# A change to a kernel

A Trainium2 kernel in Tile. Each change is traced through the code before it is run; then its result is given, and at the end why.

## The inputs

From the reference program:

~~~python
D_MODEL = 1024
BATCH = 1
SEQ = 1024
DEPTH = 1
N_MEM = 256
ATTN_HEADS = 8
ATTN_HEAD_DIM = D_MODEL // 16
DILATED_PATTERNS = ((128, 1), (512, 4), (2048, 16))
RET_HEADS = 4
RET_QK_DIM = D_MODEL // 16
RET_V_DIM = D_MODEL // 8
RET_CHUNK = 128
RET_BASE_EXP = 5
ATTN_WIDTH = ATTN_HEADS * ATTN_HEAD_DIM
RET_QK_WIDTH = RET_HEADS * RET_QK_DIM
RET_V_WIDTH = RET_HEADS * RET_V_DIM
MIX_WIDTH = ATTN_WIDTH + RET_V_WIDTH
IN_PROJ_COLS = 3 * ATTN_WIDTH + 2 * RET_QK_WIDTH + 2 * RET_V_WIDTH
MEM_HEADS = 4
MEM_HEAD_DIM = D_MODEL // MEM_HEADS
N_GROUPS = 4
EXPERTS_PER_GROUP = 8
N_EXPERTS = N_GROUPS * EXPERTS_PER_GROUP
EXPERT_TOP_K = 2
EXPERT_FF = D_MODEL // 2
MOE_BLOCK = 128
NORM_EPS = 1e-6
GN_EPS = 1e-5
NEG_INF = -1e30
kernel_name = 'hybrid_dilated_retention_hmoe_encoder'
~~~

The reference program's inputs, by name, type and shape:

~~~text
x: float32 [1, 1024, 1024]
mem: float32 [1, 256, 1024]
norm_mix_w: float32 [1, 1024]
w_in: float32 [1, 1024, 3072]
attn_q_norm_w: float32 [1, 64]
attn_k_norm_w: float32 [1, 64]
ret_decay_f: float32 [1, 4]
ret_decay_b: float32 [1, 4]
ret_gn_w: float32 [1, 512]
w_out: float32 [1, 1024, 1024]
norm_mem_w: float32 [1, 1024]
norm_memkv_w: float32 [1, 1024]
w_mq: float32 [1, 1024, 1024]
w_mkv: float32 [1, 1024, 2048]
mem_q_norm_w: float32 [1, 256]
mem_k_norm_w: float32 [1, 256]
w_mo: float32 [1, 1024, 1024]
norm_moe_w: float32 [1, 1024]
w_group: float32 [1, 1024, 4]
w_router: float32 [1, 4, 1024, 8]
w_exp_gate: float32 [1, 32, 1024, 512]
w_exp_up: float32 [1, 32, 1024, 512]
w_exp_down: float32 [1, 32, 512, 1024]
~~~

## The kernel

This version passes the check below. Parts that the changes do not touch are left out, as marked.

~~~python
import math
from contextlib import ExitStack
import concourse.bass as bass
import concourse.tile as tile
from concourse import mybir
from concourse.bass import ds
from concourse.masks import make_identity
from concourse._compat import with_exitstack
F32 = mybir.dt.float32
F32R = mybir.dt.float32r
BF16 = mybir.dt.bfloat16
I32 = mybir.dt.int32
AF = mybir.ActivationFunctionType
OP = mybir.AluOpType
AX = mybir.AxisListType.X
PSUM = bass.MemoryType.PSUM
DRAM = bass.MemoryType.DRAM
P = 128
S = 1024
D = 1024
NT = S // P
KD = D // P
NMEM = 256
NEXP = 32
# ... lines 25 to 31 left out
PADJ = 16
# ... lines 33 to 60 left out
):
# ... lines 62 to 64 left out
        if dbg is not None and name in dbg:
            nc.sync.dma_start(dbg[name], ap)
    consts = ctx.enter_context(tc.tile_pool(name="consts", bufs=1, reuse_waits="tile"))
    cur = {}
    def sm():
        return cur["small"]
# ... lines 71 to 75 left out
    def bank(tag, bufs, name):
        return cur["psum"].tile([P, 512], F32, tag=tag, bufs=bufs, name=name)
# ... lines 78 to 87 left out
        act.activation(hi, src, AF.Identity, scale=scale)
        dve.scalar_tensor_tensor(lo, src, scale, hi.bitcast(F32), op0=OP.mult, op1=OP.subtract)
    def mm3(ps, ah, al, bh, bl, first, last, **kw):
        pe.matmul(ps, ah, bh, start=first, stop=False, **kw)
        pe.matmul(ps, al, bh, start=False, stop=False, **kw)
        pe.matmul(ps, ah, bl, start=False, stop=last, **kw)
# ... lines 94 to 113 left out
        def __init__(self, src, pool_, name, scale=None):
# ... lines 115 to 156 left out
    lg = consts.tile([P, 8], F32, name="lg")
    with ExitStack() as c1:
# ... lines 159 to 161 left out
        st = c1.enter_context(tc.tile_pool(name="p1st", bufs=2, reuse_waits="tile"))
        cx = c1.enter_context(ExitStack())
        sx = cx.enter_context(tc.tile_pool(name="p1x", bufs=2, side="right", reuse_waits="tile"))
        hTh = big.tile([P, KD, S], F32R, name="hTh")
        hTl = big.tile([P, KD, S], F32R, name="hTl")
        def load_x(u):
            xt = sx.tile([P, D], F32, tag="xt", bufs=3, name=f"xt{u}")
            nc.sync.dma_start(xt, x[u * P:(u + 1) * P, :])
            return xt
        def norm_a(u):
            xt = xts.pop(u) if u in xts else load_x(u)
# ... lines 173 to 175 left out
            rs = sm().tile([P, 1], F32, tag="rs", name=f"rs{u}")
            rsqrt(rs, ss, 1, 1.0 / D, NORM_EPS, "n1")
            xn = sx.tile([P, D], F32, tag="xn", name=f"xn{u}")
            dve.tensor_scalar(xn, xt, rs, None, op0=OP.mult)
            xts["n", u] = xn
        def norm_t(u):
            xn = xts.pop(("n", u))
# ... lines 183 to 188 left out
        def proj(ps, u, w):
            us = slice(u * P, (u + 1) * P)
# ... lines 191 to 208 left out
        Wkv.scale = col_weight(memkvw, KD, "kvw_t")
# ... lines 210 to 212 left out
        def unit_qk(c, u):
# ... lines 214 to 216 left out
            def chain():
# ... lines 218 to 221 left out
                rs = sm().tile([P, 8], F32, tag="rsq", name=f"rsq{c}_{u}")
# ... lines 223 to 225 left out
            def tail():
                pt = bank("tr", 3, f"tq{c}_{u}")
# ... lines 228 to 231 left out
                us = slice(u * P, u * P + P)
# ... lines 233 to 246 left out
        def unit_rqk(c, j):
# ... lines 248 to 269 left out
            def tail():
                if not isk:
                    return
                pt = bank("tr", 3, f"tkd{f}{half}")
# ... lines 274 to 333 left out
        def attn_consts():
            tmpA, tmpF, tmpK = [st.tile([P, 512], F32, tag="po", bufs=3, name=n)[:, 0:384] for n in ("tmpA", "tmpF", "tmpK")]
            tmpI, four = tmpF.bitcast(I32), tmpK.bitcast(I32)
            for r in range(4):
                pool.iota(tmpI[32 * r:32 * r + 32, :256].rearrange("p (k r x) -> p k r x", k=2, r=4),
                          pattern=[[128, 2], [1, 4], [4, 32]], base=-64 - r, channel_multiplier=-4)
# ... lines 340 to 371 left out
        def decay_tables():
# ... lines 373 to 376 left out
            pool.iota(iti.rearrange("p (k r x) -> p k r x", k=2, r=4), pattern=[[128, 2], [1, 4], [4, 32]], base=0,
                      channel_multiplier=0)
# ... lines 379 to 442 left out
    def load_head(hd, pl, pair):
# ... lines 444 to 452 left out
        for i in range(2):
            nc.sync.dma_start(H.kd[i].bitcast(F32), kd_s[i][:, hc].rearrange("(t p) c -> p t c", p=P))
            for r in range(4):
                base = rv_s[i][256 * r:256 * r + 32, hc]
# ... lines 457 to 465 left out
        H.kv, H.W, H.py, H.sq = [None] * 4, {}, {}, {}
# ... lines 467 to 473 left out
    with ExitStack() as c2:
# ... lines 475 to 512 left out
        def v_loads_A(hp):
            for i in range(2):
                for r in range(4):
                    base = v_s[i][r, 0:32, 192 * hp:192 * hp + 192]
                    src = bass.AP(tensor=base.tensor, offset=base.offset, ap=[[768, 32], [32 * 768, 9], [1, 192]])
                    nc.sync.dma_start(vA[i][32 * r:32 * r + 32].bitcast(F32), src)
        def v_loads_B(hp):
            for i in range(2):
                for r in range(4):
                    base = v_s[i][r, PADJ:PADJ + P, 192 * hp:192 * hp + 192]
# ... lines 523 to 619 left out
        def factors_1(pr):
# ... lines 621 to 630 left out
            dve.tensor_tensor(pr.ee, n[:, None, :].to_broadcast([P, 2, 16]), pr.nn, OP.subtract)
        def factors_2(pr):
            act.activation(pr.ee, pr.ee, AF.Exp)
        def factors_3(pr):
# ... lines 635 to 640 left out
            dve.tensor_tensor(t, ee, d[:, None, :].to_broadcast([P, 2, 16]), OP.mult)
# ... lines 642 to 644 left out
        def factors_5(pr):
            pr.fT = bank("x", 1, f"rt{pr.hp}")
# ... lines 647 to 650 left out
        def scale(pr, kind, b):
            hp, t = pr.hp, pr.o["t" + kind]
            tv = t.rearrange("p (t r y) -> p t r y", t=NT, r=4) if kind == "A" else t.rearrange("p (r t y) -> p t r y", t=NT, r=4)
            ps = bank("x", 1, f"R{kind}{hp}{b}")
# ... lines 655 to 658 left out
        def finish(pr):
            hp, tA, tB = pr.hp, pr.o["tA"], pr.o["tB"]
            pool.tensor_tensor(tB.rearrange("p (r t y) -> p r t y", r=4, t=NT),
                               tA.rearrange("p (t r y) -> p r t y", r=4, t=NT),
                               tB.rearrange("p (r t y) -> p r t y", r=4, t=NT), OP.add)
# ... lines 664 to 670 left out
        at = {10: [lambda: Hs.append(load_head(0, r0, wraw_pair))]}
        def plan(n, f):
            at.setdefault(n, []).append(f)
        for hp in range(4):
# ... lines 675 to 687 left out
            for i, (kind, b) in enumerate((("A", 0), ("A", 1), ("B", 0), ("B", 1))):
                plan(n + 25 + i, lambda hp=hp, kind=kind, b=b: scale(pairs[hp], kind, b))
# ... lines 690 to 718 left out
    with ExitStack() as c3:
        open_psum(c3, "ps3")
        rc = c3.enter_context(tc.tile_pool(name="rcon", bufs=1, reuse_waits="tile"))
# ... lines 722 to 724 left out
        ones1 = rc.tile([P, 1], F32, name="ones1")
        dve.memset(ones1, 1.0)
        it = rc.tile([P, 2, 256], I32, name="it")
        dpos = rc.tile([P, 2, 256], F32, name="dpos")
        dneg = rc.tile([P, 2, 256], F32, name="dneg")
        for r in range(4):
            for ps_ in range(2):
                pool.iota(it[32 * r:32 * r + 32, ps_].rearrange("p (k r x) -> p k r x", k=2, r=4),
                          pattern=[[128, 2], [1, 4], [4, 32]], base=-128 * ps_ - r, channel_multiplier=-4)
# ... lines 734 to 736 left out
        g256 = rc.tile([P, 4], F32, name="g256")
        for f in range(2):
            rows = slice(64 * f, 64 * f + 64)
            act.activation(g256[rows], lg[rows, 4 * f:4 * f + 4], AF.Exp, scale=256.0)
        F_, B_ = slice(0, 64), slice(64, 128)
        def decay_of(H):
            dve.tensor_scalar(H.Dt, dpos, lg[:, H.hd:H.hd + 1], None, op0=OP.mult)
            dve.scalar_tensor_tensor(H.Dt, dneg, lg[:, 4 + H.hd:5 + H.hd], H.Dt, op0=OP.mult, op1=OP.add)
            act.activation(H.Dt, H.Dt, AF.Exp)
        def chunk_sum(H, c):
            ps = bank("tr", 2, f"kv{H.hd}{c}")
# ... lines 748 to 769 left out
        def ret_scores(H, c):
            hd = H.hd
            cc = slice(256 * c, 256 * c + 256)
            ps = bank("sc", 2, f"rs{hd}{c}")
            for par in range(2):
                kc = slice(256 * c + P * par, 256 * c + P * par + P)
                for j in range(2):
                    pe.matmul(ps[:, 256 * par:256 * par + 256], H.KS[:, kc], H.QQ[j][:, cc], start=j == 0, stop=j == 1)
# ... lines 778 to 782 left out
        def ret_low(H, c):
            w, wh = H.W[c]
            wl = rw.tile([P, 512], F32R, tag="wl", bufs=3, name=f"wl{H.hd}{c}")
            dve.tensor_tensor(wl, w, wh.bitcast(F32), OP.subtract)
            H.W[c] = wh, wl
        def ret_out(H, c):
            hd = H.hd
            hf, ci = divmod(c, 2)
            if ci == 0:
                H.py[hf] = bank("o", 3, f"py{hd}{hf}")
            if c == 0:
                H.yo = rw.tile([P, S], F32, tag="yo", name=f"yo_{hd}")
            cc = slice(256 * c, 256 * c + 256)
            (Sh, Sl), (wh, wl), v, qd = H.S[c], H.W.pop(c), H.v, H.qd
            dst = H.py[hf][:, 256 * ci:256 * ci + 256]
            ops = [(Sh, qd[0][:, cc]), (Sl, qd[0][:, cc]), (Sh, qd[1][:, cc])]
            for par in range(2):
                t = 2 * c + par
                pc = slice(256 * par, 256 * par + 256)
# ... lines 802 to 805 left out
        def ret_gate(H, hf):
# ... lines 807 to 809 left out
            hs = slice(512 * hf, 512 * hf + 512)
            dve.scalar_tensor_tensor(H.yo[:, hs], H.py[hf], gn[:, hd:hd + 1], H.gt[:, hs], op0=OP.mult, op1=OP.mult)
        def ret_var(H, hf):
            if hf == 0:
                H.pv = bank("va", 1, f"pv{H.hd}")
# ... lines 815 to 817 left out
        def ret_rstd(H):
            H.rs = sm().tile([P, NT], F32, tag="grs", name=f"grs{H.hd}")
            rsqrt(H.rs, H.pv[:, 0:NT], NT, 1.0 / P, GN_EPS, "gn")
        def ret_rows(H):
            ps = bank("tr", 2, f"grt{H.hd}")
            pe.transpose(ps[0:NT, 0:P], H.rs, ident)
            H.rT = sm().tile([NT, P], F32, tag="rT", name=f"grT{H.hd}")
            dve.tensor_copy(H.rT, ps[0:NT, 0:P])
        def ret_norm(H):
            hd = H.hd
            ro = rw.tile([P, S], F32, tag="ro", bufs=1, name=f"ro{hd}")
            rov = ro.rearrange("p (r t y) -> p t r y", t=NT, r=4)
            for hf in range(2):
                psR = bank("sc", 2, f"gR{hd}{hf}")
                for i in range(4):
                    c = 4 * hf + i
                    pe.matmul(psR[:, i * P:i * P + P], ident[0:NT, c:c + 1].to_broadcast([NT, P]), H.rT,
# ... lines 835 to 897 left out
    with ExitStack() as c4:
# ... lines 899 to 901 left out
        st = c4.enter_context(tc.tile_pool(name="p4st", bufs=3, reuse_waits="tile"))
        mixh = big.tile([P, KD, S], F32R, name="mixh")
        mixl = big.tile([P, KD, S], F32R, name="mixl")
        Wo.pool = whl
        for k in range(KD):
# ... lines 907 to 912 left out
        for s_ in range(16):
            c, u = divmod(s_, 8)
            us, ccol = slice(u * P, u * P + P), slice(512 * c, 512 * c + 512)
            xt = st.tile([P, 512], F32, tag="xr", name=f"xr{c}_{u}")
            nc.sync.dma_start(xt, x[us, ccol])
            ps = bank("mm", 4, f"po{c}_{u}")
            for k in range(KD):
                wh, wl = Wo.w[c][k]
                mm3(ps, mixh[:, k, us], mixl[:, k, us], wh, wl, k == 0, k == KD - 1)
# ... lines 922 to 925 left out
            dve.tensor_tensor(xt, ps, xt, OP.add)
            nc.sync.dma_start(x1_s[us, ccol], xt)
# ... lines 928 to 930 left out
    prob_s = scratch.tile([S, D], F32, name="prob_s")
    h3_s = scratch.tile([S, D], F32, name="h3_s")
    list_s = scratch.tile([NEXP * CAP, 2], F32, name="list_s")
    xlist_s = scratch.tile([NX * P, 2], F32, name="xlist_s")
    mp = ctx.enter_context(tc.tile_pool(name="moeper", bufs=1, reuse_waits="tile"))
    lists = mp.tile([P, NEXP, 2], F32, name="lists")
    idx = mp.tile([P, NEXP], I32, name="idx")
    masks = mp.tile([P, NT, 2, NEXP], F32, name="masks")
    ranks = mp.tile([P, NT, NEXP], F32, name="ranks")
    ents = mp.tile([P, NT, 2, 2], F32, name="ents")
# ... lines 941 to 944 left out
    with ExitStack() as c5:
        cv = c5.enter_context(ExitStack())
        ck = c5.enter_context(ExitStack())
        vper = cv.enter_context(tc.tile_pool(name="p5v", bufs=1, side="right", reuse_waits="tile"))
        kper = ck.enter_context(tc.tile_pool(name="p5k", bufs=1, side="right", reuse_waits="tile"))
        kT = [kper.tile([P, 8, NMEM], F32R, name=f"kT{i}") for i in range(2)]
        vT = [vper.tile([P, 8, NMEM], F32R, name=f"vT{i}") for i in range(2)]
        def row_norm(st, xt, xn, name):
            ss = sm().tile([P, 1], F32, tag="ss", name=name + "ss")
            act.activation(xn, xt, AF.Square, accum_out=ss)
            rs = sm().tile([P, 1], F32, tag="rs", name=name + "rs")
            rsqrt(rs, ss, 1, 1.0 / D, NORM_EPS, "n1")
            return rs
        def norm_rows(st, xt, name):
            xn = st.tile([P, D], F32, tag="xn", bufs=2, name=name + "xn")
# ... lines 960 to 969 stand in the diff
            return res
        def split_T(hi, lo, banks):
            for kk, ps in enumerate(banks):
                split(hi[:, 4 * kk:4 * kk + 4], lo[:, 4 * kk:4 * kk + 4], ps.rearrange("p (k t) -> p k t", k=4))
        def head_norm(st, ps, name):
            psv = ps.rearrange("p (h d) -> p h d", h=2)
            sq = st.tile([P, 512], F32, tag="sq", bufs=1, name=name + "sq")
            act.activation(sq, ps, AF.Square)
            ss = sm().tile([P, 2], F32, tag="ssm", name=name + "ss")
            dve.tensor_reduce(ss, sq.rearrange("p (h d) -> p h d", h=2), axis=AX, op=OP.add)
            rs = sm().tile([P, 2], F32, tag="rsm", name=name + "rs")
            rsqrt(rs, ss, 2, 1.0 / 256, NORM_EPS, "nm")
            kn = st.tile([P, 512], F32, tag="kn", bufs=2, name=name + "kn")
            dve.tensor_tensor(kn.rearrange("p (h d) -> p h d", h=2), psv, rs[:, :, None].to_broadcast([P, 2, 256]),
                              OP.mult)
            return kn
        def four_T(kn, name):
            pt = bank("tr", 3, name)
            for i in range(4):
                pe.transpose(pt[:, i * P:i * P + P], kn[:, i * P:i * P + P], ident)
            return pt
        with ExitStack() as c7:
            open_psum(c7, "ps7")
            wqp = c7.enter_context(tc.tile_pool(name="p7w", bufs=8, reuse_waits="tile"))
            mw_t = col_weight(memw, KD, "mw_t")
            Wq = Weights(w_mq, wqp, "wq", mw_t)
            with ExitStack() as c6:
                big = c6.enter_context(tc.tile_pool(name="p6big", bufs=1, reuse_waits="tile"))
                whl = c6.enter_context(tc.tile_pool(name="p6whl", bufs=4, reuse_waits="tile"))
                st = c6.enter_context(tc.tile_pool(name="p6st", bufs=2, reuse_waits="tile"))
# ... lines 1000 to 1003 left out
                memh = big.tile([P, KD, NMEM], F32R, name="memh")
                meml = big.tile([P, KD, NMEM], F32R, name="meml")
                xns = []
                for m in range(2):
                    xt = st.tile([P, D], F32, tag="xt", name=f"mt{m}")
                    nc.sync.dma_start(xt, mem[m * P:m * P + P, :])
                    xns.append(norm_rows(st, xt, f"mem{m}"))
                for i in range(2):
                    Wkv.split(0, i)
                for m in range(2):
                    ms = slice(m * P, m * P + P)
                    split_T(memh[:, :, ms], meml[:, :, ms], rows_T(xns[m], f"mem{m}"))
                for i in range(2, 4):
                    Wkv.split(0, i)
                def unit_key(c, m):
                    ms = slice(m * P, m * P + P)
                    ps = bank("mm", 3, f"mk{c}{m}")
                    kn = []
                    def main():
                        for k in range(KD):
                            wh, wl = Wkv.w[c][k]
                            mm3(ps, memh[:, k, ms], meml[:, k, ms], wh, wl, k == 0, k == KD - 1)
# ... lines 1026 to 1033 left out
                def unit_value(c, f2):
                    ps = bank("mm", 3, f"mv{c}{f2}")
                    def main():
                        for fi in range(2):
                            f = 2 * f2 + fi
                            fs = slice(f * P, f * P + P)
                            for k in range(KD):
                                wh, wl = Wkv.w[c][k]
                                mm3(ps[:, 256 * fi:256 * fi + 256], wh[:, fs], wl[:, fs], memh[:, k], meml[:, k],
                                    k == 0, k == KD - 1)
                    def chain():
                        f0 = 4 * (c - 2) + 2 * f2
# ... lines 1046 to 1066 left out
            st = c7.enter_context(tc.tile_pool(name="p7st", bufs=2, reuse_waits="tile"))
            Wm = Weights(w_mo, None, "wm")
            X, HH, QQ_, QP, SP_, PR, KN = {}, {}, {}, {}, {}, {}, {}
            def x1_load(u):
                X[u] = st.tile([P, D], F32, tag="xt", name=f"x1t{u}")
                nc.sync.dma_start(X[u], x1_s[u * P:u * P + P, :])
            def q_feat(u, banks):
                HH[u] = [st.tile([P, KD, P], F32R, tag=f"hh{i}", name=f"hh{i}_{u}") for i in range(2)]
                split_T(HH[u][0], HH[u][1], banks)
            def q_proj(u, c):
                ps = QP[u, c] = bank("mm", 3, f"mq{u}{c}")
                for k in range(KD):
                    wh, wl = Wq.w[c][k]
                    mm3(ps, HH[u][0][:, k], HH[u][1][:, k], wh, wl, k == 0, k == KD - 1)
            def q_norm(u, c):
                KN[u, c] = head_norm(st, QP.pop((u, c)), f"mq{u}{c}")
            def q_T(u, c):
                return four_T(KN.pop((u, c)), f"mqt{u}{c}")
            def q_split(u, c, pt):
                QQ_[u, c] = [st.tile([P, 4, P], F32R, tag=f"qT{i}", name=f"qT{i}_{u}{c}") for i in range(2)]
                split(QQ_[u, c][0], QQ_[u, c][1], pt.rearrange("p (f t) -> p f t", f=4))
            def m_scores(u, c):
                sp = SP_[u, c] = bank("sc", 2, f"ms{u}{c}")
                qh, ql = QQ_.pop((u, c))
# ... lines 1091 to 1095 left out
            def m_softmax(u, c):
                sp = SP_.pop((u, c))
                if c == 0:
                    PR[u] = st.tile([P, 4, NMEM], F32, tag="prob", name=f"prob{u}")
                prob = PR[u]
                mx = sm().tile([P, 2], F32, tag="mmx", name=f"mmx{u}{c}")
                dve.tensor_reduce(mx, sp.rearrange("p (h m) -> p h m", h=2), axis=AX, op=OP.max)
                dve.tensor_scalar(mx, mx, -1.0, None, op0=OP.mult)
                den = sm().tile([P, 2], F32, tag="mden", name=f"mden{u}{c}")
                for h in range(2):
                    act.activation(prob[:, 2 * c + h], sp[:, 256 * h:256 * h + 256], AF.Exp, bias=mx[:, h:h + 1],
                                   accum_out=den[:, h:h + 1])
                dve.reciprocal(den, den)
                dve.tensor_tensor(prob[:, 2 * c:2 * c + 2], prob[:, 2 * c:2 * c + 2],
                                  den[:, :, None].to_broadcast([P, 2, NMEM]), OP.mult)
                if c == 1:
                    nc.sync.dma_start(prob_s[u * P:u * P + P, :], PR.pop(u).rearrange("p h m -> p (h m)"))
            x1_load(0)
            x1_load(1)
            XN = {0: norm_rows(st, X.pop(0), "c0")}
            q_feat(0, rows_T(XN.pop(0), "c0"))
            XN[1] = norm_rows(st, X.pop(1), "c1")
            for u in range(NT + 1):
                if u < NT - 2:
                    x1_load(u + 2)
                tb = rows_T(XN.pop(u + 1), f"c{u + 1}") if u + 1 < NT else None
                if u < NT:
# ... lines 1123 to 1125 left out
                if tb:
                    q_feat(u + 1, tb)
                if u > 0:
                    m_scores(u - 1, 0)
                    pt = q_T(u - 1, 1)
                if u < NT:
                    q_proj(u, 1)
                if u > 0:
                    q_split(u - 1, 1, pt)
                if u < NT:
# ... lines 1136 to 1138 left out
                if u + 2 < NT:
                    XN[u + 2] = norm_rows(st, X.pop(u + 2), f"c{u + 2}")
                if u > 0:
                    m_scores(u - 1, 1)
                if u < NT:
# ... lines 1144 to 1169 left out
                nc.sync.dma_start(dst, src)
        raws = Raws()
        with ExitStack() as c8:
            open_psum(c8, "ps8")
            vwp = c8.enter_context(tc.tile_pool(name="p8vw", bufs=1, reuse_waits="tile"))
            VW = [vwp.tile([P, 8, D], F32R, name=f"VW{i}") for i in range(2)]
            rc = c8.enter_context(tc.tile_pool(name="p8con", bufs=1, reuse_waits="tile"))
            with ExitStack() as c9:
                Wm.pool = c9.enter_context(tc.tile_pool(name="p9whl", bufs=4, reuse_waits="tile"))
                moew_b = rc.tile([P, D], F32, name="moew_b")
                nc.sync.dma_start(moew_b, bass.AP(tensor=moew.tensor, offset=moew.offset, ap=[[0, P], [1, D]]))
                wr = rc.tile([P, KD, 36], F32, name="wr")
                nc.sync.dma_start(wr, w_route.rearrange("(k p) c -> p k c", p=P))
                moew_t = rc.tile([P, KD], F32, name="moew_t")
# ... lines 1184 to 1190 stand in the diff
                onesb = rc.tile([P, P], BF16, name="onesb")
                tl = rc.tile([P, 1], I32, name="tl")
# ... lines 1193 to 1200 stand in the diff
                dve.tensor_copy(tokp, ii[:, 0:NT])
                pool.iota(tl, pattern=[[0, 1]], base=S, channel_multiplier=1)
                dve.tensor_copy(lists[:, :, 0], tl.to_broadcast([P, NEXP]))
                dve.tensor_copy(xlast, tl)
                dve.memset(lists[:, :, 1], 0.0)
                nc.sync.dma_start(list_s.rearrange("(e s) c -> s e c", s=CAP), lists[0:CAP])
                macc = rc.tile([P, NEXP], BF16, name="macc")
                dve.memset(macc, 0.0)
                for c in range(2):
                    cc = slice(512 * c, 512 * c + 512)
                    for h in range(4):
                        if c == 0:
# ... lines 1213 to 1219 stand in the diff
                                mm3(ps, vT[0][:, f, ms], vT[1][:, f, ms], wh, wl, dk == 0, dk == 1)
                            split(VW[0][:, 2 * h + m, cc], VW[1][:, 2 * h + m, cc], ps)
                        if c == 0:
                            Wm.split(1, h)
            cv.close()
# ... lines 1225 to 1234 stand in the diff
                PT[u] = [st.tile([P, 8, P], F32R, tag=f"pT{i}", name=f"pT{i}_{u}") for i in range(2)]
# ... lines 1236 to 1254 stand in the diff
            def logits(u):
                pl_ = LG[u] = bank("lg", 2, f"lg{u}")
# ... lines 1257 to 1292 stand in the diff
                                      ohg[:, :, None].to_broadcast([P, 4, 8]), oh[:, None, :].to_broadcast([P, 4, 8]),
# ... lines 1294 to 1310 stand in the diff
                dve.tensor_tensor(dst, pr[:, 0:NEXP], dst, OP.add)
                md = sm().tile([P, 2, NEXP], F32, tag="md", name=f"md{u}")
                dve.tensor_tensor(md, masks[:, u], dst[:, None, :].to_broadcast([P, 2, NEXP]), OP.mult)
                di = sm().tile([P, 2], I32, tag="di", name=f"di{u}")
# ... lines 1315 to 1355 stand in the diff
            pe.matmul(pc[:, 0:NEXP], onesb, macc, start=True, stop=True)
            nbi = sm().tile([P, NEXP], I32, tag="nbi", name="nbi")
            dve.tensor_scalar(nblk, pc[:, 0:NEXP], float(-CAP), 0.0, op0=OP.add, op1=OP.max)
            dve.tensor_scalar(nblk, nblk, float(P - 1), None, op0=OP.add)
            dve.tensor_copy(nbi, nblk)
            dve.tensor_scalar(nbi, nbi, 7, None, op0=OP.logical_shift_right)
            dve.tensor_copy(nblk, nbi)
            nxf = sm().tile([P, 1], F32, tag="nxf", name="nxf")
            dve.tensor_reduce(nxf, nblk, axis=AX, op=OP.add)
            dve.tensor_copy(nxi, nxf)
    if dbg is not None and dbg.get("stop") == "2":
        nc.sync.dma_start(dbg["x2"], out)
        nc.sync.dma_start(dbg["h3"], h3_s)
        nc.sync.dma_start(dbg["lists"], lists[0:CAP])
        return
    with ExitStack() as c10:
# ... lines 1372 to 1374 left out
        st = c10.enter_context(tc.tile_pool(name="est", bufs=2, reuse_waits="tile"))
        class Block:
# ... lines 1377 to 1386 left out
            def gather(self):
                pool.indirect_dma_start(out=self.xg[0:self.ns], out_offset=None, in_=h3_s,
                                        in_offset=bass.IndirectOffsetOnAxis(ap=self.ix, axis=0),
                                        bounds_check=S - 1, oob_is_err=False)
            def x_T(self):
                self.xb = []
                ns = self.ns
                for kk in range(2):
                    pt = bank("tr", 2, f"xt{self.n}{kk}")
                    for i in range(4):
                        pe.transpose(pt[:, i * ns:i * ns + ns], self.xg[0:ns, (4 * kk + i) * P:(4 * kk + i + 1) * P],
                                     ident[0:ns, 0:ns])
                    self.xb.append(pt)
            def x_split(self):
                ns = self.ns
                self.x = [st.tile([P, KD, P], F32R, tag=f"x{i}", name=f"x{i}_{self.n}") for i in range(2)]
                for kk in range(2):
                    split(self.x[0][:, 4 * kk:4 * kk + 4, 0:ns], self.x[1][:, 4 * kk:4 * kk + 4, 0:ns],
                          self.xb[kk][:, 0:4 * ns].rearrange("p (f t) -> p f t", f=4))
            def gate_up(self, pre):
                ns = self.ns
                self.ps = [bank("gu", 4, f"p{i}{self.n}") for i in range(2)]
                for i in range(8):
                    if i >= pre:
                        self.split(i)
                    h, l = self.pairs.pop(i)
                    t = i // 2
                    for j in range(2):
                        k = 4 * (t // 2) + 2 * (i % 2) + j
                        mm3(self.ps[t % 2][0:ns], self.x[0][:, k, 0:ns], self.x[1][:, k, 0:ns], h[:, j], l[:, j],
                            k == 0, k == KD - 1)
# ... lines 1418 to 1423 left out
            def h_T(self):
                ns = self.ns
                self.hb = bank("tr", 2, f"ht{self.n}")
# ... lines 1427 to 1433 left out
            def down(self):
                ns = self.ns
                self.py = [bank("y", 2, f"py{self.n}{c}") for c in range(2)]
                for k in range(4):
                    self.split(8 + k)
                    h, l = self.pairs.pop(8 + k)
# ... lines 1440 to 1442 left out
            def put(self):
                ns = self.ns
                yo = st.tile([P, D], F32, tag="yo", name=f"yo{self.n}")
                for c in range(2):
                    act.activation(yo[0:ns, 512 * c:512 * c + 512], self.py[c][0:ns], AF.Identity, scale=self.gate)
                pool.indirect_dma_start(out=out, out_offset=bass.IndirectOffsetOnAxis(ap=self.ix, axis=0),
                                        in_=yo[0:ns], in_offset=None, bounds_check=S - 1, oob_is_err=False,
                                        compute_op=OP.add)
        xgs = [st.tile([P, D], F32, tag=f"xg{i}", bufs=1, name=f"xg{i}") for i in range(2)]
# ... lines 1452 to 1485 left out
        def expert_x(wg, wu, wd, ix, gate):
# ... lines 1487 to 1493 left out
            xg = xc.tile([P, D], F32, tag="xgx", name="xgx")
# ... lines 1495 to 1505 left out
        xc = c10.enter_context(tc.tile_pool(name="xcon", bufs=1, reuse_waits="tile"))
        nx = nc.values_load(nxi[0:1, 0:1], min_val=0, max_val=NX)
        with tc.If(nx > 0):
# ... lines 1509 to 1516 left out
            dve.tensor_tensor(xrow, a, nblk, OP.subtract)
# ... lines 1518 to 1520 left out
            pool.iota(bi, pattern=[[1, NX]], base=0, channel_multiplier=0)
            dve.tensor_copy(bf, bi)
            cmpb = xc.tile([P, NX, NEXP], F32, name="cmpb")
            dve.tensor_tensor(cmpb, a[:, None, :].to_broadcast([P, NX, NEXP]),
                              bf[:, :, None].to_broadcast([P, NX, NEXP]), OP.is_le)
            dve.tensor_reduce(bf, cmpb, axis=AX, op=OP.add)
# ... lines 1527 to 1529 left out
            dve.tensor_copy(xl_[:, :, 0], xlast.to_broadcast([P, NX]))
            dve.memset(xl_[:, :, 1], 0.0)
            nc.sync.dma_start(xlist_s.rearrange("(e s) c -> s e c", s=P), xl_)
            for u in range(NT):
                dst = xc.tile([P, NEXP], F32, tag="xdst", name=f"xdst{u}")
                dve.tensor_scalar(dst, ranks[:, u], float(CAP), 65536.0, op0=OP.is_lt, op1=OP.mult)
                dve.tensor_tensor(dst, dst, ranks[:, u], OP.add)
                dve.tensor_tensor(dst, dst, xrow, OP.add)
                md = xc.tile([P, 2, NEXP], F32, tag="xmd", name=f"xmd{u}")
                dve.tensor_tensor(md, masks[:, u], dst[:, None, :].to_broadcast([P, 2, NEXP]), OP.mult)
                df = xc.tile([P, 2], F32, tag="xdf", name=f"xdf{u}")
                di = xc.tile([P, 2], I32, tag="xdi", name=f"xdi{u}")
                dve.tensor_reduce(df, md, axis=AX, op=OP.add)
                dve.tensor_copy(di, df)
                for j in range(2):
                    pool.indirect_dma_start(out=xlist_s,
                                            out_offset=bass.IndirectOffsetOnAxis(ap=di[:, j:j + 1], axis=0),
                                            in_=ents[:, u, j], in_offset=None, bounds_check=NX * P - 1,
                                            oob_is_err=False)
            with tc.For_i(0, nx, 1) as b:
                eid = nc.values_load(bi[0:1, ds(b, 1)], engines=[mybir.EngineType.SP], min_val=0, max_val=NEXP - 1)
                ent = xc.tile([P, 2], F32, tag="xent", name="xent")
                nc.sync.dma_start(ent, xlist_s[ds(b * P, P), :])
                xi = xc.tile([P, 1], I32, tag="xi", name="xi")
                dve.tensor_copy(xi, ent[:, 0:1])
                expert_x(w_gate[ds(eid, 1)].rearrange("o d f -> (o d) f"),
                       w_up[ds(eid, 1)].rearrange("o d f -> (o d) f"),
                       w_down[ds(eid, 1)].rearrange("o d f -> (o d) f"), xi, ent[:, 1:2])
_OUT_ROWS = S
def kernel(**inputs):
# ... lines 1560 to 1567 left out
    layout = {
        "x": a["x"][0].reshape(S // 4, 4, D).transpose(1, 0, 2).reshape(S, D),
        "mem": a["mem"][0],
        "mixw": cols(a["norm_mix_w"][0], KD),
# ... lines 1572 to 1577 left out
        "memw": cols(a["norm_mem_w"][0], KD),
        "memkvw": cols(a["norm_memkv_w"][0], KD),
# ... lines 1580 to 1585 left out
        "w_route": np.concatenate([a["w_router"][0].transpose(1, 0, 2).reshape(D, NEXP), a["w_group"][0]], axis=1),
# ... lines 1587 to 1596 left out
    args.append(nc.dram_tensor("out_0_dram", (_OUT_ROWS, D), _mybir.dt.float32, kind="ExternalOutput").ap())
# ... lines 1598 to 1601 left out
    return np.ascontiguousarray(y.reshape(4, S // 4, D).transpose(1, 0, 2)).reshape(1, S, D)
~~~

## The check

Each version is built for the chip and then run in the instruction-level simulator with its race detector on. The run must end, and the outputs must be finite and agree with the reference within bounds. A version can fail by a data race, a semaphore race, a deadlock, NaN or inf, wrong values, a read of memory that it has not written, or a refusal by the build. The simulator fills memory that was never written with NaN and refuses most reads of bytes that still belong to an earlier tile. Tile gives a tile its slot at its first write; tiles of one tag take their slots in the order in which the code first writes them, while other ready work may be reordered; a deadlock over slots is found when the kernel is built. The race detector takes semaphore waits and drains, with what follows from them, as order. Queue order serves between TensorE's matmuls and transposes, except in the row-tile case below; on another engine it does not order a compute instruction's write after an earlier compute instruction's read, whatever the distance. It also counts as data races, when nothing orders them, two engines on one PSUM bank and 32-partition quadrant, reads included; two matmuls from different row tiles of one tiling mode into one bank and quadrant; and two Pool instructions in which different Q7 cores both read or both write the same 16 partitions, the cores being counted from each operand's start partition. A wait on an engine's compute instruction covers its earlier compute instructions. Most reads of SBUF or PSUM bytes last written under another tensor's name are refused, padding included.

## Change 1, to the kernel above

~~~diff
--- before.py
+++ after.py
@@ -960,10 +960,10 @@
             rs = row_norm(st, xt, xn, name)
             dve.tensor_scalar(xn, xt, rs, None, op0=OP.mult)
             return xn
-        def rows_T(xn, name):
+        def rows_T(xn, name, n=3):
             res = []
             for kk in range(2):
-                ps = bank("tr", 3, f"{name}tr{kk}")
+                ps = bank("tr", n, f"{name}tr{kk}")
                 for k in range(4):
                     pe.transpose(ps[:, k * P:(k + 1) * P], xn[:, (4 * kk + k) * P:(4 * kk + k + 1) * P], ident)
                 res.append(ps)
@@ -1184,7 +1184,7 @@
                 nc.sync.dma_start(moew_t, moew.rearrange("o (k p) -> (o p) k", p=P))
                 dve.tensor_tensor(wr, wr, moew_t[:, :, None].to_broadcast([P, KD, 36]), OP.mult)
                 ii = rc.tile([P, P], I32, name="ii")
-                io8 = rc.tile([P, 8], F32, name="io8")
+                down8 = rc.tile([P, 8], F32, name="down8")
                 base_e = rc.tile([P, NEXP], F32, name="base_e")
                 tokp = rc.tile([P, NT], F32, name="tokp")
                 before = rc.tile([P, P], BF16, name="before")
@@ -1193,8 +1193,8 @@
                 dve.memset(onesb, 1.0)
                 pool.iota(ii, pattern=[[1, P]], base=0, channel_multiplier=-1)
                 dve.tensor_scalar(before, ii, 0.0, None, op0=OP.is_gt)
-                pool.iota(ii[:, 0:8], pattern=[[1, 8]], base=0, channel_multiplier=0)
-                dve.tensor_copy(io8, ii[:, 0:8])
+                pool.iota(ii[:, 0:8], pattern=[[-1, 8]], base=8, channel_multiplier=0)
+                dve.tensor_copy(down8, ii[:, 0:8])
                 pool.iota(ii[:, 0:NEXP], pattern=[[CAP, NEXP]], base=0, channel_multiplier=0)
                 dve.tensor_copy(base_e, ii[:, 0:NEXP])
                 pool.iota(ii[:, 0:NT], pattern=[[P, NT]], base=0, channel_multiplier=1)
@@ -1213,7 +1213,7 @@
                             Wm.split(0, h)
                         for m in range(2):
                             ms = slice(m * P, m * P + P)
-                            ps = bank("mm", 3, f"vw{c}{h}{m}")
+                            ps = bank("mm", 2, f"vw{c}{h}{m}")
                             for dk in range(2):
                                 f = 2 * h + dk
                                 wh, wl = Wm.w[c][f]
@@ -1225,10 +1225,12 @@
             raws.pools[1] = ce.enter_context(tc.tile_pool(name="ew1", bufs=EW1, side="right", reuse_waits="tile")), "ew", EW1
             st = c8.enter_context(tc.tile_pool(name="p8st", bufs=2, reuse_waits="tile"))
             XR, PT, HB, LG, RT, RS = {}, {}, {}, {}, {}, {}
-            def p_load(u):
+            def x_load(u):
                 us = slice(u * P, u * P + P)
                 XR[u] = st.tile([P, D], F32, tag="xt", bufs=3, name=f"x1b{u}")
                 nc.sync.dma_start(XR[u], x1_s[us, :])
+            def p_load(u):
+                us = slice(u * P, u * P + P)
                 PR[u] = st.tile([P, D], F32, tag="pr", name=f"prb{u}")
                 nc.sync.dma_start(PR[u], prob_s[us, :])
             def p_split(u, banks):
@@ -1236,19 +1238,19 @@
                 split_T(PT[u][0], PT[u][1], banks)
             def y_proj(u, c):
                 cc = slice(512 * c, 512 * c + 512)
-                ps = bank("mm", 3, f"y{u}{c}")
+                ps = bank("mm", 2, f"y{u}{c}")
                 for f in range(8):
                     mm3(ps, PT[u][0][:, f], PT[u][1][:, f], VW[0][:, f, cc], VW[1][:, f, cc], f == 0, f == 7)
                 return ps
+            def h_rms(u):
+                h3 = HB["n", u] = st.tile([P, D], F32, tag="h3", name=f"h3{u}")
+                RS[u] = row_norm(st, XR[u], h3, f"e{u}")
             def h_norm(u):
-                xt = XR.pop(u)
-                nc.sync.dma_start(out[u * P:u * P + P, :], xt)
-                h3 = st.tile([P, D], F32, tag="h3", name=f"h3{u}")
-                rs = RS[u] = row_norm(st, xt, h3, f"e{u}")
+                xt, h3 = XR.pop(u), HB.pop(("n", u))
                 dve.scalar_tensor_tensor(h3.rearrange("t (k p) -> t p k", k=KD), xt.rearrange("t (p k) -> t p k", k=KD),
-                                         rs, moew_b.rearrange("t (p k) -> t p k", k=KD), op0=OP.mult, op1=OP.mult)
+                                         RS[u], moew_b.rearrange("t (p k) -> t p k", k=KD), op0=OP.mult, op1=OP.mult)
                 nc.sync.dma_start(h3_s[u * P:u * P + P, :], h3)
-            def h_feat(u, banks):
+            def x_feat(u, banks):
                 hT = HB[u] = st.tile([P, KD, P], F32, tag="h3T", bufs=1, name=f"h3T{u}")
                 for kk, pt in enumerate(banks):
                     act.activation(hT[:, 4 * kk:4 * kk + 4], pt.rearrange("p (f t) -> p f t", f=4), AF.Copy)
@@ -1257,36 +1259,30 @@
                 hT = HB.pop(u)
                 for k in range(KD):
                     pe.matmul(pl_[:, 0:36], hT[:, k], wr[:, k], start=k == 0, stop=k == KD - 1)
-            def first_max(u, v, iota, width, tag, m):
+            def first_max(u, v, width, tag, m):
                 dve.tensor_reduce(m, v, axis=AX, op=OP.max)
                 t = sm().tile([P, width], F32, tag=tag + "t", name=f"{tag}t{u}")
                 mn = sm().tile([P, 1], F32, tag=tag + "m", name=f"{tag}m{u}")
                 oh = sm().tile([P, width], F32, tag=tag + "o", name=f"{tag}o{u}")
-                dve.tensor_scalar(t, v, m, -16.0, op0=OP.is_equal, op1=OP.mult)
-                dve.tensor_tensor(t, t, iota, OP.add)
-                dve.tensor_reduce(mn, t, axis=AX, op=OP.min)
+                dve.scalar_tensor_tensor(t, v, m, down8[:, 0:width], op0=OP.is_equal, op1=OP.mult)
+                dve.tensor_reduce(mn, t, axis=AX, op=OP.max)
                 dve.tensor_scalar(oh, t, mn, None, op0=OP.is_equal)
                 return oh
             def choose(u):
                 lgt = sm().tile([P, 36], F32, tag="lgt", name=f"lgt{u}")
-                dve.tensor_scalar(lgt, LG.pop(u)[:, 0:36], RS.pop(u), None, op0=OP.mult)
+                dve.tensor_copy(lgt, LG.pop(u)[:, 0:36])
                 sc = sm().tile([P, 8], F32, tag="rsc", name=f"rsc{u}")
                 gv = lgt[:, 32:36]
-                ohg = first_max(u, gv, io8[:, 0:4], 4, "fg", sc[:, 0:1])
-                eg = sm().tile([P, 4], F32, tag="eg", name=f"eg{u}")
-                dve.tensor_scalar(eg, gv, sc[:, 0:1], None, op0=OP.subtract)
-                act.activation(eg, eg, AF.Exp, accum_out=sc[:, 1:2])
+                ohg = first_max(u, gv, 4, "fg", sc[:, 0:1])
                 t84 = sm().tile([P, 8, 4], F32, tag="t84", name=f"t84{u}")
                 es = sm().tile([P, 8], F32, tag="es", name=f"es{u}")
                 dve.tensor_tensor(t84, lgt[:, 0:32].rearrange("p (g j) -> p j g", g=4),
                                   ohg[:, None, :].to_broadcast([P, 8, 4]), OP.mult)
                 dve.tensor_reduce(es, t84, axis=AX, op=OP.add)
-                oh1 = first_max(u, es, io8, 8, "f1", sc[:, 2:3])
+                oh1 = first_max(u, es, 8, "f1", sc[:, 2:3])
                 e2 = sm().tile([P, 8], F32, tag="e2", name=f"e2{u}")
                 dve.scalar_tensor_tensor(e2, oh1, -3.0e38, es, op0=OP.mult, op1=OP.add)
-                oh2 = first_max(u, e2, io8, 8, "f2", sc[:, 3:4])
-                dve.tensor_tensor(sc[:, 4:5], sc[:, 3:4], sc[:, 2:3], OP.subtract)
-                act.activation(sc[:, 4:5], sc[:, 4:5], AF.Exp)
+                oh2 = first_max(u, e2, 8, "f2", sc[:, 3:4])
                 mkf = masks[:, u]
                 for j, oh in enumerate((oh1, oh2)):
                     dve.tensor_tensor(mkf[:, j].rearrange("p (g e) -> p g e", g=4),
@@ -1294,17 +1290,25 @@
                                       OP.mult)
                 mb = RT[u] = sm().tile([P, NEXP], BF16, tag="mb", name=f"mb{u}")
                 dve.tensor_tensor(mb, mkf[:, 0], mkf[:, 1], OP.add)
-                dve.tensor_scalar(sc[:, 5:6], sc[:, 4:5], 1.0, None, op0=OP.add)
-                dve.tensor_tensor(sc[:, 5:6], sc[:, 5:6], sc[:, 1:2], OP.mult)
-                ent = ents[:, u]
+                LG["g", u] = lgt, sc
+            def gates(u):
+                lgt, sc = LG.pop(("g", u))
+                rs, ent = RS[u], ents[:, u]
+                eg = sm().tile([P, 5], F32, tag="eg", name=f"eg{u}")
+                dve.tensor_scalar(eg[:, 0:4], lgt[:, 32:36], sc[:, 0:1], None, op0=OP.subtract)
+                dve.tensor_tensor(eg[:, 4:5], sc[:, 3:4], sc[:, 2:3], OP.subtract)
+                act.activation(eg, eg, AF.Exp, scale=rs)
+                dve.tensor_reduce(sc[:, 1:2], eg[:, 0:4], axis=AX, op=OP.add)
+                dve.scalar_tensor_tensor(sc[:, 5:6], eg[:, 4:5], 1.0, sc[:, 1:2], op0=OP.add, op1=OP.mult)
                 dve.reciprocal(ent[:, 0, 1:2], sc[:, 5:6])
-                dve.tensor_tensor(ent[:, 1, 1:2], ent[:, 0, 1:2], sc[:, 4:5], OP.mult)
-                dve.tensor_copy(ent[:, :, 0], tokp[:, u:u + 1].to_broadcast([P, 2]))
+                dve.tensor_tensor(ent[:, 1, 1:2], ent[:, 0, 1:2], eg[:, 4:5], OP.mult)
+            def rank(u):
+                pr = LG["r", u] = bank("lg", 2, f"pr{u}")
+                pe.matmul(pr[:, 0:NEXP], before, RT[u], start=True, stop=False)
+                pe.matmul(pr[:, 0:NEXP], onesb, macc, start=False, stop=True)
+                pool.tensor_tensor(macc, macc, RT.pop(u), OP.add)
             def place(u):
-                mb = RT.pop(u)
-                pr = bank("lg", 2, f"pr{u}")
-                pe.matmul(pr[:, 0:NEXP], before, mb, start=True, stop=False)
-                pe.matmul(pr[:, 0:NEXP], onesb, macc, start=False, stop=True)
+                pr = LG.pop(("r", u))
                 dst = sm().tile([P, NEXP], F32, tag="dst", name=f"dst{u}")
                 dve.tensor_scalar(dst, pr[:, 0:NEXP], float(CAP), 65536.0, op0=OP.is_ge, op1=OP.mult)
                 dve.tensor_tensor(dst, dst, base_e, OP.add)
@@ -1315,41 +1319,60 @@
                 df = sm().tile([P, 2], F32, tag="df", name=f"df{u}")
                 dve.tensor_reduce(df, md, axis=AX, op=OP.add)
                 dve.tensor_copy(di, df)
+                dve.tensor_copy(ranks[:, u], pr[:, 0:NEXP])
                 for j in range(2):
                     pool.indirect_dma_start(out=list_s, out_offset=bass.IndirectOffsetOnAxis(ap=di[:, j:j + 1], axis=0),
                                             in_=ents[:, u, j], in_offset=None, bounds_check=NEXP * CAP - 1,
                                             oob_is_err=False)
-                dve.tensor_copy(ranks[:, u], pr[:, 0:NEXP])
-                dve.tensor_tensor(macc, macc, mb, OP.add)
+            def residual(u, c, ps):
+                cc = slice(512 * c, 512 * c + 512)
+                dve.tensor_tensor(XR[u][:, cc], ps, XR[u][:, cc], OP.add)
             with tc.manual_schedule():
+                for u in range(NT):
+                    pool.tensor_copy(ents[:, u, :, 0], tokp[:, u:u + 1].to_broadcast([P, 2]))
                 p_load(0)
                 p_load(1)
-                p_split(0, rows_T(PR.pop(0), "pt0"))
+                x_load(0)
+                x_load(1)
+                p_split(0, rows_T(PR.pop(0), "pt0", 4))
                 for u in range(NT + 1):
+                    last = u == NT
                     if u + 2 < NT:
                         p_load(u + 2)
+                    if u > 0:
+                        nc.sync.dma_start(out[(u - 1) * P:u * P, :], XR[u - 1])
                     for _ in range(2):
                         if raws.n < 4 + EW1:
                             raws.load_next()
-                    tb = rows_T(PR.pop(u + 1), f"pt{u + 1}") if u + 1 < NT else None
-                    if u < NT:
+                    if u + 1 < NT:
+                        tb = rows_T(PR.pop(u + 1), f"pt{u + 1}", 4)
+                    if u > 0:
+                        xb = rows_T(XR[u - 1], f"xt{u - 1}", 4)
+                    if not last:
                         ps = y_proj(u, 0)
+                    if u + 1 < NT:
+                        p_split(u + 1, tb)
+                    if u > 1:
+                        place(u - 2)
                     if u > 0:
+                        x_feat(u - 1, xb)
+                        h_rms(u - 1)
                         logits(u - 1)
-                    if tb:
-                        p_split(u + 1, tb)
+                        if not last:
+                            h_norm(u - 1)
+                    if u + 2 < NT:
+                        x_load(u + 2)
+                    if not last:
+                        residual(u, 0, ps)
+                        ps = y_proj(u, 1)
                     if u > 0:
                         choose(u - 1)
-                    if u < NT:
-                        dve.tensor_tensor(XR[u][:, 0:512], ps, XR[u][:, 0:512], OP.add)
-                        ps = y_proj(u, 1)
-                    if u > 0:
-                        place(u - 1)
-                    if u < NT:
-                        dve.tensor_tensor(XR[u][:, 512:], ps, XR[u][:, 512:], OP.add)
-                        xt = XR[u]
-                        h_norm(u)
-                        h_feat(u, rows_T(xt, f"h3t{u}"))
+                        gates(u - 1)
+                        rank(u - 1)
+                    if not last:
+                        residual(u, 1, ps)
+                place(NT - 1)
+                h_norm(NT - 1)
             nc.sync.dma_start(lists[0:CAP], list_s.rearrange("(e s) c -> s e c", s=CAP))
             dve.tensor_copy(idx[0:CAP], lists[0:CAP, :, 0])
             pc = bank("lg", 2, "pcnt")
~~~

### Trace

1. Hunks in order.
 - `rows_T` gains `n=3` as the buffer count of PSUM tag `tr`.
 - `io8` becomes `down8`, an SBUF constant [P,8]; its iota becomes `pattern=[[-1, 8]], base=8`.
 - Tag `mm` drops from 3 to 2 buffers at `vw...` and at `y_proj`.
 - `p_load` splits into `x_load` and `p_load`.
 - `h_norm` splits into `h_rms` and `h_norm`, and its `out` store moves to the loop; `h_feat` becomes `x_feat`.
 - `first_max` uses a descending weight and a max.
 - `choose` works on unscaled logits; `gates` and `rank` are split off; `macc` is now added on Pool.
 - `place` runs one trip later; `ranks` is copied before the DMAs.
 - Pool copies the token column of `ents`; the loop is reordered under `manual_schedule`.

2. PSUM total. Each `bank` is [P,512] F32, 2 KiB, one bank. The `ps8` pool held tr 3 + mm 3 + lg 2 = 8. Every `rows_T` call in the new loop passes 4, both `mm` sites say 2, and `lg` stays 2: 4 + 2 + 2 = 8. The default of 3 is left to the `ps7` callers. It fits in the 8 banks.

3. Could the four `tr` banks block? Before the loop, `pt0` takes banks 0 and 1 and is split. Trip 0 takes two for `tb`(1); `p_split(1, tb)` frees them. Trip 1 takes two for `tb`(2) and two for `xb`(0), and both are consumed in that trip by `p_split` and `x_feat`. In PE order, both `rows_T` calls come before `y_proj(u, 0)`, and their slots await only the previous trip's splits and copies. At trip 8 only `xb`(7) is made. No more than four are live.

4. `mm` with two: trip u allocates y(u,0), read by `residual(u, 0, ps)` before `y_proj(u, 1)`; y(u,1) is read by `residual(u, 1, ps)` at the trip's end. In the `vw` loop each bank is split immediately. Two suffice.

5. `lg` with two, now that a rank bank survives into the next trip. Trip 1: lg0, freed by `dve.tensor_copy(lgt, ...)`, then pr0. Trip 2: `place(0)` reads pr0 and comes before `logits(1)`; lg1 and pr1 follow. Trip 8: `place(6)`, lg7, pr7; `place(7)` follows the loop, and `pcnt` comes after. No waiter precedes its releaser in written order, so no cycle.

6. Slots of `xt`, 3 buffers: x0 and x1 before the loop, x2 in trip 0. Trip 1 runs `h_norm(0)`, which pops XR[0], then `x_load(3)` reuses x0's slot. Its earlier users (the residual adds, the `out` store, transposes, Square and the product) are all written before the load, which waits for their last use. Trip 5 loads x7; trips 6 and 7 load none. XR[7] is popped by the final `h_norm(NT - 1)`. `residual(u, ...)` always finds XR[u], loaded two trips before or in the prologue.

7. Other rings: PR(u+2) takes PR(u)'s slot, whose transposes were issued in trip u-1. PT(u+1) takes PT(u-1)'s slot while PT(u) is read by both `y_proj` calls: two live, two buffers. `h3`: h3(u-1) is written and stored in one trip, except h3(7), which is finished last with no later allocation. `h3T` with one buffer is read by `logits(u - 1)` in its own trip. The dictionary keys ("n",u), ("g",u), ("r",u) do not meet the integer keys.

8. Does the sync queue stall? `out` at trip u awaits `residual(u-1, 1)`, which is earlier; `x_load` awaits `h_norm(u-1)`, also earlier; the raw loads go into a count bounded by `4 + EW1`. Every wait points backward in written order. XR[u-1] is final before its store, since both residuals ran in trip u-1.

9. Selection arithmetic. The iota gives 8,7,...,1. `t = (v==m)*down8`, its max picks the lowest matching index, and `oh` compares against it; nonmatches are 0 and cannot equal a max of at least 1. Width 4 uses 8..5. Operands are all SBUF F32, with a [P,1] scalar `m`, legal on VectorE.

10. Is deferring the scale right? Logits from raw x are rs times short of the normalized ones; rs is positive, so the order stands. `act.activation(eg, eg, AF.Exp, scale=rs)` gives exp(rs*(g-max)) in columns 0-3 and exp(rs*(m2-m1)) in column 4. Differences are at most 0, so no overflow. The Trainium skill's ScalarE activation page allows a per-partition pointer scale in `func(scale * in + bias)`. The denominator (1+e)*sum and the second gate e/denominator match the removed lines. RS(u-1) is set by `h_rms(u-1)` earlier in the trip. `e2` with -3.0e38 stays finite.

11. `macc`: `rank(u)` multiplies with `macc` holding tiles below u, then Pool adds RT(u). The counts are small integers, exact in bf16. Pool touches SBUF only and starts at partition 0, so its core ranges agree. Matmul read to Pool write, Pool write to the next matmul, and the DVE memset to the first read are cross-engine edges that Tile tracks on this tile; `pc` reads after the last add.

12. `ents`: can the Pool-written column race its readers? Shapes are [P,2] with step 2 against a broadcast of `tokp`, which lives in `rc`, still open. DVE's gates write column 1, disjoint bytes. `in_=ents[:, u, j]` in `place` follows both writes, and Tile orders a DMA after both producers. All four entries per row are written before the DMA. The Trainium skill's DMA page asks for a completion wait between dependent DMAs; the `lists` reload from `list_s` still follows the last `place`, through the same tile.

13. Who writes sc[:,1:2] and sc[:,5:6]? `gates` writes both before reading. sc[:,4:5] is no longer read. `eg` grows by one column, which is negligible for space. `masks[:, u]`, set in `choose`, is read in `place` a trip later and has its own index per u.

14. Bank sharing: `place` on DVE reads pr twice before that slot is given to PE again. `x_feat` reads `tr` banks on ACT alone; `split` reads one bank from ACT and DVE as unchanged code, and Tile serializes same-bank pairs. No new pair on one bank escapes this.

15. Forecast: no fault was found. The riskiest new access is the delayed `place(u - 2)` holding a bank of `lg` across trips; its position before `logits(u - 1)` closes it. Next is Pool's `macc` update, closed by tile dependencies. A pass is expected, with residual risk in unprinted helpers.

Verdict before the run: it passes the check (chance of passing: 88 in 100).

### Result

The version passed the check.

## Why change 1 passed

A near version deadlocked:

~~~text
DeadlockException: Deadlock detected!
Tile x1b3_9400 (needed by I-9401, InstDMACopy from kernel.py::1231) is waiting for a slot of tag 'xt' of pool 'p8st' (bufs=3); all of that tag's slots are held by x1b0_9300, x1b1_9304, x1b2_9324.
If the tiles on a line above must be live at the same time, raise bufs= for their tag or give some of them another tag.
  line 1615, in kernel: with _tile.TileContext(nc) as tc:
~~~

From that version to this one:

~~~diff
--- before.py
+++ after.py
@@ -1226,8 +1226,10 @@
             st = c8.enter_context(tc.tile_pool(name="p8st", bufs=2, reuse_waits="tile"))
             XR, PT, HB, LG, RT, RS = {}, {}, {}, {}, {}, {}
-            def p_load(u):
+            def x_load(u):
                 us = slice(u * P, u * P + P)
                 XR[u] = st.tile([P, D], F32, tag="xt", bufs=3, name=f"x1b{u}")
                 nc.sync.dma_start(XR[u], x1_s[us, :])
+            def p_load(u):
+                us = slice(u * P, u * P + P)
                 PR[u] = st.tile([P, D], F32, tag="pr", name=f"prb{u}")
                 nc.sync.dma_start(PR[u], prob_s[us, :])
@@ -1331,4 +1333,6 @@
                 p_load(0)
                 p_load(1)
+                x_load(0)
+                x_load(1)
                 p_split(0, rows_T(PR.pop(0), "pt0", 4))
                 for u in range(NT + 1):
@@ -1357,4 +1361,6 @@
                         if not last:
                             h_norm(u - 1)
+                    if u + 2 < NT:
+                        x_load(u + 2)
                     if not last:
                         residual(u, 0, ps)
~~~

The riskiest place is the ring of three `xt` slots in pool `p8st`. The change keeps `XR[u - 1]` alive one trip longer: `h_norm(u - 1)`, its last reader, now runs in trip u, with the store to `out` and `rows_T(XR[u - 1], ...)` in that trip too.

In this version `x_load(u + 2)` stands after `h_norm(u - 1)`. In trip 1, x0 has had its last use, so x1, x2 and x3 fit three slots. Trip 5 loads x7, the last.

In the near version `p_load` wrote `XR[u]` as well, and `p_load(u + 2)` opens the trip. In trip 1 that asks for x3 while x0, x1 and x2 are held: exactly the message's x1b3 waiting on x1b0, x1b1 and x1b2. The store of x0 comes later in the code on the same sync queue, inside `tc.manual_schedule()`, so x0 cannot be released first. Splitting the loads and moving `x_load` below `h_norm` removes that deadlock: x3 still waits for x0's slot, but only on earlier code.

The kernel before the change also loaded at the trip's start, but there `h_norm(u)` and its `rows_T` finished `XR[u]` within trip u. The deciding rule, that a tile needs a free slot of its tag at its first write, comes from the check's text and the message.

On a chip. No chip run of this version is shown, and a pass in the simulator leaves that open.

The trace in hindsight. Step 6 decided it: "Trip 1 runs `h_norm(0)`, which pops XR[0], then `x_load(3)` reuses x0's slot." That is the order the near version lacks. Step 8 agrees, with every wait pointing backward.

Step 14 is false in "reads pr twice": `place` reads `pr` three times, in the `tensor_scalar`, in the `tensor_tensor` add and in the copy to `ranks`. All three stand before the next use of that bank, so its conclusion holds.

Step 15 ranks the `lg` bank as riskiest; the near run's message names `xt`.

Step 8's bound on raw loads rests partly on `raws`, whose lines are left out. The result settles, for the build and simulator, the doubts over the `lg`, `tr` and `mb`-to-`macc` orderings.

To carry over. When a change defers the last reader of a tile to a later trip under a manual schedule, count the live tiles of its tag at the next load and check that the load is written after that last reader.
